# A change to a kernel

A Trainium2 kernel in Tile. Each change is traced through the code before it is run; then its result is given, and at the end why.

## The inputs

From the reference program:

~~~python
D_MODEL = 1024
BATCH = 1
SEQ = 512
DEPTH = 2
HEAD_DIM = 64
ROT_DIM = HEAD_DIM // 4
ROPE_THETA = 500000.0
EPS = 1e-6
Q_BLOCK = 128
A_HEADS = 4
IDX_HEADS = 8
IDX_DIM = 64
INDEX_TOPK = 256
B_HEADS = 4
MOBA_BLOCK = 256
MOBA_TOPK = 3
MOBA_Q_CHUNK = 16
C_HEADS = 4
C_VDIM = 2 * HEAD_DIM
D_FF = 2816
WIDTH_A = A_HEADS * HEAD_DIM
WIDTH_B = B_HEADS * HEAD_DIM
WIDTH_C = C_HEADS * C_VDIM
MIX_WIDTH = WIDTH_A + WIDTH_B + WIDTH_C
IN_SPLITS = (A_HEADS * HEAD_DIM, HEAD_DIM, HEAD_DIM, IDX_HEADS * IDX_DIM, IDX_DIM, IDX_HEADS,
             B_HEADS * HEAD_DIM, B_HEADS * HEAD_DIM, B_HEADS * HEAD_DIM,
             C_HEADS * 2 * HEAD_DIM, C_HEADS * 2 * HEAD_DIM, C_HEADS * C_VDIM,
             D_MODEL, D_MODEL, D_MODEL)
IN_WIDTH = sum(IN_SPLITS)
kernel_name = 'hybrid_dsa_moba_diffattn_macaron'
_drawn_inputs = setup_inputs
def setup_inputs(seed: int = 0) -> dict:
    key = jax.random.key(seed)
    ks = jax.random.split(key, 14)
    x = jax.random.normal(ks[0], (BATCH, SEQ, D_MODEL), jnp.float32)
    offset = jax.random.randint(ks[1], (BATCH, 1), 0, 4096, dtype=jnp.int32)
    positions = (offset + jnp.arange(SEQ, dtype=jnp.int32)[None, :]).astype(jnp.int32)
    norm_g = 1.0 + 0.02 * jax.random.normal(ks[2], (DEPTH, 3, D_MODEL), jnp.float32)
    w_in = jax.random.normal(ks[3], (DEPTH, D_MODEL, IN_WIDTH), jnp.float32) * D_MODEL ** -0.5
    qk_norm_g = 1.0 + 0.02 * jax.random.normal(ks[4], (DEPTH, 6, HEAD_DIM), jnp.float32)
    lambda_params = 0.1 * jax.random.normal(ks[5], (DEPTH, 4, HEAD_DIM), jnp.float32)
    diff_subln_g = 1.0 + 0.02 * jax.random.normal(ks[6], (DEPTH, C_VDIM), jnp.float32)
    w_branch = jnp.concatenate([
        jax.random.normal(ks[7], (DEPTH, WIDTH_A, D_MODEL), jnp.float32) * WIDTH_A ** -0.5,
        jax.random.normal(ks[8], (DEPTH, WIDTH_B, D_MODEL), jnp.float32) * WIDTH_B ** -0.5,
        jax.random.normal(ks[9], (DEPTH, WIDTH_C, D_MODEL), jnp.float32) * WIDTH_C ** -0.5], axis=1)
    w_out = jax.random.normal(ks[10], (DEPTH, D_MODEL, D_MODEL), jnp.float32) * D_MODEL ** -0.5
    ffn_w_gate = jax.random.normal(ks[11], (DEPTH, 2, D_MODEL, D_FF), jnp.float32) * D_MODEL ** -0.5
    ffn_w_up = jax.random.normal(ks[12], (DEPTH, 2, D_MODEL, D_FF), jnp.float32) * D_MODEL ** -0.5
    ffn_w_down = jax.random.normal(ks[13], (DEPTH, 2, D_FF, D_MODEL), jnp.float32) * D_FF ** -0.5
    return {'x': x, 'positions': positions, 'norm_g': norm_g, 'w_in': w_in, 'qk_norm_g': qk_norm_g,
            'lambda_params': lambda_params, 'diff_subln_g': diff_subln_g, 'w_branch': w_branch,
            'w_out': w_out, 'ffn_w_gate': ffn_w_gate, 'ffn_w_up': ffn_w_up, 'ffn_w_down': ffn_w_down}
def setup_inputs(seed=0):
    import zlib
    import numpy as np
    out = dict(_drawn_inputs(seed))
    spreads = {}
    factors = {'qk_norm_g': 3.599, 'diff_subln_g': 4.379}
    for name, (base, spread) in spreads.items():
        noise = np.random.default_rng([zlib.crc32(name.encode()), seed]).standard_normal(out[name].shape)
        drawn = base * np.exp(spread * noise) if base else spread * noise
        out[name] = __import__('jax').numpy.asarray(drawn.astype(out[name].dtype))
    for name, factor in factors.items():
        out[name] = (out[name] * factor).astype(out[name].dtype)
    return out
~~~

## The kernel

This version passes the check below. Parts that the changes do not touch are left out, as marked.

~~~python
import itertools
import math
from collections import deque
from contextlib import ExitStack, contextmanager, nullcontext
import numpy as np
import concourse.bass as bass
import concourse.tile as tile
from concourse import mybir
from concourse.masks import make_identity
from concourse._compat import with_exitstack
F32 = mybir.dt.float32
F32R = mybir.dt.float32r
BF16 = mybir.dt.bfloat16
I32 = mybir.dt.int32
AF = mybir.ActivationFunctionType
ALU = mybir.AluOpType
AX = mybir.AxisListType
P = 128
T = 512
NT = T // P
D = 1024
KD = D // P
DFF = 2816
NF = DFF // P
DEPTH = 2
HD = 64
EPS = 1e-6
TOPK = 128
NEG = -1e30
TAKEN = -3e38
WCOLS = 1024
SLOTS = 52
T1 = 3
P0 = 4
P1 = 2
PT = 6
ST = 2
RAW = 4
QL = 4
HL = 4
BANKS = {"mm": 2, "sc": 3, "tr": 3}
WARM = 9
RATE = 1
PICKS = 0.36
LAG_I, LAG_N = 4, 7
LAG_S, LAG_H = 4, 3
LAG_T, LAG_C, LAG_V = 3, 5, 2
AHEAD = 4
FF_PARTS = [4, 4, 4, 4, 6]
PLAIN = 4
H2 = T // 2
Q4 = KD // 2
INV_FREQ = [float.fromhex(h) for h in (
    "0x1.0000000000000p+0", "0x1.8d275e0000000p-3", "0x1.3411900000000p-5", "0x1.ddee9c0000000p-8",
    "0x1.72ba440000000p-10", "0x1.1f91f00000000p-12", "0x1.be21880000000p-15", "0x1.5a0f4e0000000p-17")]
_SPLITS = [256, 64, 64, 512, 64, 8, 256, 256, 256, 512, 512, 512, 1024, 1024, 1024]
_OFF = np.cumsum([0] + _SPLITS)
QA, KA, VA, QI, KI, WI, QB, KB, VB, QC, KC, VC, GA, GB, GC = [
    np.arange(_OFF[i], _OFF[i + 1]) for i in range(15)]
GROUPS = {
    "qi": QI,
    "ki": np.concatenate([KI, VB, WI]),
    "b": np.concatenate([QB, KB]),
    "c0": np.concatenate([QC[:256], KC[:256]]),
    "vc": VC,
    "c1": np.concatenate([QC[256:], KC[256:]]),
    "a": np.concatenate([QA, KA, VA]),
}
@with_exitstack
def trunk_kernel(ctx, tc, xt_in, pos_in, ng_in, wgu, wdn, wgrp, wgate, wbr_s, wbr_c, wo, qkg_in, lam_in, subg_in, out):
    nc = tc.nc
    V, S, G, PE = nc.vector, nc.scalar, nc.gpsimd, nc.tensor
    const = ctx.enter_context(tc.tile_pool(name="const", bufs=1))
    big = ctx.enter_context(tc.tile_pool(name="big", bufs=1))
    wp = ctx.enter_context(tc.tile_pool(name="wp", bufs=1))
    tmp = ctx.enter_context(tc.tile_pool(name="tmp", bufs=2))
    phase = []
    sm = ctx.enter_context(tc.tile_pool(name="sm", bufs=3))
    ps = ctx.enter_context(tc.tile_pool(name="ps", bufs=1, space=bass.MemoryType.PSUM))
    dram = ctx.enter_context(tc.tile_pool(name="dram", bufs=1, space=bass.MemoryType.DRAM))
    _n = [0]
    def nm(s):
        _n[0] += 1
        return f"{s}_{_n[0]}"
    def bank(tag="mm"):
        return ps.tile([P, 512], F32, tag=tag, name=nm(tag), bufs=BANKS[tag])
    def slot(dt=F32, tag="h", cols=512):
        return big.tile([P, cols], dt, tag=tag, name=nm(tag), bufs=SLOTS)
    def temp(tag, dt=F32, cols=512, bufs=2):
        return (phase[-1] if tag in ("p0", "p1", "pt", "e", "u") else tmp).tile([P, cols], dt, tag=tag, name=nm(tag), bufs=bufs)
    zeros = tmp.tile([P, T], BF16, name="zeros", tag="t2", bufs=2)
    V.memset(zeros, 0.0)
    idle = bank("tr")
    for _ in range(WARM):
        PE.matmul(idle, zeros[:, :P], zeros, start=True, stop=True)
    ident = const.tile([P, P], F32, name="ident")
    make_identity(nc, ident)
    ident_r = const.tile([P, P], F32R, name="ident_r")
    V.tensor_copy(ident_r, ident)
    one = const.tile([P, 1], F32, name="one")
    V.memset(one, 1.0)
    ones = const.tile([P, P], F32R, name="ones")
    V.tensor_copy(ones, one.to_broadcast([P, P]))
    mean_col = const.tile([P, 1], F32, name="mean_col")
    V.memset(mean_col, 1.0 / D)
    neghalf = const.tile([P, 16], F32, name="neghalf")
    V.memset(neghalf, -0.5)
    causal = const.tile([P, 512], BF16, name="causal")
    V.memset(causal, 0.0)
    G.affine_select(out=causal[:, 384:], in_=causal[:, 384:], compare_op=ALU.is_ge, fill=NEG, base=0,
                    pattern=[[-1, P]], channel_multiplier=1)
    ng = const.tile([P, DEPTH * 3 * KD], F32, name="ng")
    nc.scalar.dma_start(ng, ng_in)
    qkg = const.tile([P, DEPTH * 6, HD], F32, name="qkg")
    subg = const.tile([P, DEPTH], F32, name="subg")
    x = [slot() for _ in range(KD)]
    warm = const.tile([P, 1], F32, name="warm")
    S.activation(warm, mean_col, AF.Silu)
    lam_init = [0.8 - 0.6 * math.exp(-0.3 * l) for l in range(DEPTH)]
    neg_lam = const.tile([P, DEPTH], F32, name="neg_lam")
    rc = const.tile([P, NT, 16], F32, name="rc")
    rs = const.tile([P, NT, 16], F32, name="rs")
    def tables_loads():
        lp = phase[-1].tile([P, DEPTH, 4, HD], F32, name="lp", tag="e", bufs=2)
        posi = const.tile([P, NT], I32, name="posi")
        nc.scalar.dma_start(qkg, bass.AP(tensor=qkg_in.tensor, offset=qkg_in.offset,
                                         ap=[[0, P], [1, DEPTH * 6 * HD]]))
        nc.scalar.dma_start(lp, bass.AP(tensor=lam_in.tensor, offset=lam_in.offset,
                                        ap=[[0, P], [1, DEPTH * 4 * HD]]))
        nc.scalar.dma_start(posi, pos_in)
        nc.scalar.dma_start(subg, subg_in)
        return lp, posi
    def tables(lp, posi):
        V.tensor_scalar(qkg[:, 0::2, :], qkg[:, 0::2, :], HD ** -0.5, None, op0=ALU.mult)
        lprod = tmp.tile([P, DEPTH, 2, HD], F32, name="lprod", tag="t1", bufs=T1)
        for l in range(DEPTH):
            V.tensor_tensor(lprod[:, l], lp[:, l, 0::2, :], lp[:, l, 1::2, :], op=ALU.mult)
        lsum = const.tile([P, DEPTH, 2], F32, name="lsum")
        V.reduce_sum(lsum, lprod, axis=AX.X)
        lexp = const.tile([P, DEPTH, 2], F32, name="lexp")
# ... lines 141 to 145 left out
        posf = const.tile([P, NT, 1], F32, name="posf")
        V.tensor_copy(posf.rearrange("p t o -> p (t o)"), posi)
        invf = const.tile([P, 1, 8], F32, name="invf")
        for i, f in enumerate(INV_FREQ):
            V.memset(invf[:, :, i:i + 1], f)
        ang = const.tile([P, NT, 8], F32, name="ang")
        kk = const.tile([P, NT, 8], F32, name="kk")
        V.tensor_tensor(ang, posf.to_broadcast([P, NT, 8]), invf.to_broadcast([P, NT, 8]), op=ALU.mult)
# ... lines 154 to 157 left out
        c1, c2 = 25 / 4, 17 / 512
# ... lines 159 to 171 left out
    def behind(ins):
        traced = nc.cur_bb.bb.instructions
        start = len(traced)
        yield
        for i in nc.cur_bb.bb.instructions[start:]:
            tc.add_manual_dep(i, ins.name,
                              mybir.DependencyInfo(mybir.DependencyClass.NoSync, mybir.DependencyReason.DATA),
                              reason="behind")
    def load_w(src, cols, pieces=1):
        raw = wp.tile([P, WCOLS], F32, tag="raw", name=nm("raw"), bufs=RAW)
        hi = wp.tile([P, WCOLS], F32R, tag="hi", name=nm("hi"), bufs=HL)
        lo = wp.tile([P, WCOLS], F32R, tag="lo", name=nm("lo"), bufs=HL)
        for i in range(pieces):
            sl = slice(i * cols // pieces, (i + 1) * cols // pieces)
            nc.sync.dma_start(raw[:, sl], src[:, sl])
            S.activation(hi[:, sl], raw[:, sl], AF.Copy)
            V.tensor_tensor(lo[:, sl], raw[:, sl], hi[:, sl].bitcast(F32), op=ALU.subtract)
        return hi, lo
    def mm3(o, ah, al, bh, bl, first, last, onto=False):
        PE.matmul(o, ah, bl, start=first, stop=False, skip_group_check=onto)
        PE.matmul(o, ah, bh, start=False, stop=False, skip_group_check=onto)
        last_mm[0] = PE.matmul(o, al, bh, start=False, stop=last, skip_group_check=onto)
        return last_mm[0]
    last_mm = [None]
    class Norm:
        def __init__(self, idx):
            self.idx = idx
            self.h, self.l = {}, {}
            self.ops = {j: [] for j in range(1, 8)}
            self.acc = temp("acc", bufs=1)
            self.squared = 0
            self.stages = [self.mean_square, self.broadcast]
            self.tag = "tr" if idx % 3 == 1 else "mm"
        def gain(self, c):
            return ng[:, self.idx * KD + c:self.idx * KD + c + 1]
        def fold(self, i):
            L, R = slice(0, H2), slice(H2, T)
# ... lines 209 to 230 left out
        def chunk(self, c, xc, squares=True):
            h, l = slot(F32R), slot(F32R)
            S.activation(h, xc, AF.Copy, scale=self.gain(c))
            V.scalar_tensor_tensor(l, xc, self.gain(c), h.bitcast(F32), op0=ALU.mult, op1=ALU.subtract)
            self.h[c], self.l[c] = h, l
            if squares:
                self.square(xc)
        def square(self, xc):
            if self.squared == 0:
                S.activation(self.acc, xc, AF.Square)
            else:
                sq = temp("t0")
                S.activation(sq, xc, AF.Square)
                V.tensor_tensor(self.acc, self.acc, sq, op=ALU.add)
            self.squared += 1
        def advance(self, mm):
            if self.stages:
                with behind(mm.ins):
                    stage = self.stages.pop(0)
                    stage()
                    if stage == self.mean_square:
                        self.diagonals()
        def mean_square(self):
            p = bank(self.tag)
            for t in range(NT):
                PE.matmul(p[:, t:t + 1], self.acc[:, t * P:(t + 1) * P], mean_col, start=True, stop=True)
            ms = sm.tile([P, NT], F32, name=nm("ms"), tag="ms")
            V.tensor_scalar(ms, p[:, :NT], EPS, None, op0=ALU.add)
            self.rn = sm.tile([P, NT, 1], F32, name=nm("rn"), tag="rn")
            G.tensor_tensor(self.rn.rearrange("p t o -> p (t o)"), ms, neghalf[:, :NT], op=ALU.pow)
        def diagonals(self):
            parts = sm.tile([P, 2, NT, 1], F32R, name=nm("rnp"), tag="rnp", bufs=1)
            V.tensor_copy(parts[:, 0], self.rn)
            V.tensor_tensor(parts[:, 1], self.rn, parts[:, 0].bitcast(F32), op=ALU.subtract)
            self.dg = [tmp.tile([P, T], F32R, tag=tag, name=nm("dg"), bufs=b) for tag, b in (("t1", T1), ("t2", 2))]
            for e, dg in enumerate(self.dg):
                V.tensor_tensor(dg.rearrange("p (t q) -> p t q", t=NT), ident_r[:, None, :].bitcast(F32).to_broadcast([P, NT, P]),
                                parts[:, e].bitcast(F32).to_broadcast([P, NT, P]), op=ALU.mult)
        def broadcast(self):
            pb = bank(self.tag)
            for e, dg in enumerate(self.dg):
                PE.matmul(pb, ones, dg, start=e == 0, stop=e == 1)
            self.rb = temp("rb", bufs=1)
            S.activation(self.rb, pb, AF.Copy)
    class Split:
        def __init__(self, tiles, src):
            self.tiles, self.src = tiles, src
            self.h = self.l = None
        def hi(self):
            self.h, self.l = self.tiles()
            S.activation(self.h, self.src, AF.Copy)
        def lo(self):
            V.tensor_tensor(self.l, self.src, self.h.bitcast(F32), op=ALU.subtract)
        def at(self, i):
            sl = slice(i * P, (i + 1) * P)
            return self.h[:, sl], self.l[:, sl]
    @contextmanager
    def in_order():
        traced = nc.cur_bb.bb.instructions
        start = len(traced)
        yield
        last = {}
        for i in traced[start:]:
            if i.engine in last:
                tc.add_manual_dep(i, last[i.engine].name,
                                  mybir.DependencyInfo(mybir.DependencyClass.NoSync, mybir.DependencyReason.DATA),
                                  reason="in order")
            last[i.engine] = i
    def raw_w():
        return wp.tile([P, WCOLS], F32, tag="raw", name=nm("raw"), bufs=RAW)
    def wide(cols=WCOLS):
        return lambda: tuple(wp.tile([P, WCOLS], F32R, tag=t, name=nm(t), bufs=HL)[:, :cols] for t in ("hi", "lo"))
    def quarter():
        return tuple(phase[-1].tile([P, 512], F32R, tag=t, name=nm(t), bufs=QL) for t in ("qhi", "qlo"))
    def hidden():
        return slot(F32R), slot(F32R)
    L, R = slice(0, H2), slice(H2, T)
    class Plain:
        def __init__(self, n, src, pieces=1):
            self.n = n
            raws = [raw_w(), raw_w()]
            self.g, self.u = (Split(wide(), r) for r in raws)
            for p in range(pieces):
                sl = slice((pieces - 1 - p) * WCOLS // pieces, (pieces - p) * WCOLS // pieces)
                for j, r in enumerate(raws):
                    nc.sync.dma_start(r[:, sl], src[:, j * WCOLS + sl.start:j * WCOLS + sl.stop])
            self.early, self.mid, self.defer, self.rest = [self.g], [], [self.u], []
        def sums(self):
            pass
        def load_rest(self):
            pass
        def mm(self, to, w, k, order):
            return mm3(to, *w.at(k // 2 + (0 if k % 2 else Q4)), self.n.h[k], self.n.l[k], k == order[0], k == order[-1])
        def banks(self):
            self.pg, self.pu = bank("tr"), bank("sc")
        def parts(self, to, w):
            def part(j):
                for k in (2 * j, 2 * j + 1):
                    self.mm(to, w, k, range(KD))
            return [lambda j=j: part(j) for j in range(4)]
        def first(self):
            self.banks()
            return self.parts(self.pg, self.g)
        def second(self):
            return self.parts(self.pu, self.u)
        def left(self): pass
        def right(self): pass
        def early_u(self): pass
        def late_u(self): pass
        def scaled(self):
            self.e = temp("t0")
            V.tensor_tensor(self.e, self.pg, self.n.rb, op=ALU.mult)
        def silu(self):
            self.s = temp("t1", bufs=T1)
            S.activation(self.s, self.e, AF.Silu)
        def half(self):
            V.tensor_tensor(self.s, self.s, self.n.rb, op=ALU.mult)
            self.hf = temp("t2")
        def done(self):
            V.tensor_tensor(self.hf, self.pu, self.s, op=ALU.mult)
            self.out = Split(hidden, self.hf)
    class Folded(Plain):
        def __init__(self, n, src):
            self.n = n
            ph = phase[-1]
            self.r0 = raw_w()
            self.sa = ph.tile([P, WCOLS], F32, tag="sa", name=nm("sa"), bufs=2)
            self.src = src
            nc.sync.dma_start(self.sa, src[:, 512:1536])
            nc.sync.dma_start(self.r0, src[:, :WCOLS])
            for j in (1, 0):
                G.dma_start(self.sa[:, j * 512:(j + 1) * 512], src[:, 1536:], accum_op=ALU.add)
            self.a1, self.s31 = Split(wide(), self.r0), Split(wide(), self.sa)
        def load_rest(self):
            a22 = phase[-1].tile([P, 512], F32, tag="a22", name=nm("a22"), bufs=2)
            nc.sync.dma_start(a22, self.src[:, 1024:1536])
            self.a22 = Split(quarter, a22)
        def sums(self):
            sb = phase[-1].tile([P, WCOLS], F32, tag="sb", name=nm("sb"), bufs=1)
            V.tensor_tensor(sb[:, :512], self.r0[:, 512:], self.sa[:, 512:], op=ALU.add)
            V.tensor_tensor(sb[:, 512:], self.r0[:, :512], sb[:, :512], op=ALU.add)
            self.s2, self.s4 = Split(quarter, sb[:, :512]), Split(quarter, sb[:, 512:])
            self.early, self.mid, self.defer, self.rest = [self.a1], [self.s2], [self.s31, self.s4], [self.a22]
        def product(self, j, to, first):
            w, at = {1: (self.a1, 4), 2: (self.a1, 0), 3: (self.s4, 0), 4: (self.a22, 0), 5: (self.s31, 4),
                     6: (self.s2, 0), 7: (self.s31, 0)}[j]
            for i in range(Q4):
                mm3(to, *w.at(at + i), *self.n.ops[j][i], first and i == 0, i == Q4 - 1, not first)
        def first(self):
            self.q, self.o = bank("sc"), bank("tr")
            ql, o = self.q[:, L], self.o
            return [lambda: self.product(1, ql, True), lambda: self.product(2, o[:, L], True), lambda: self.product(6, ql, False)]
        def second(self):
            ql, o = self.q[:, L], self.o
            return [lambda: self.product(5, o[:, R], True), lambda: self.product(7, ql, False),
                    lambda: self.product(3, o[:, R], False), lambda: self.product(4, ql, False)]
        def left(self):
            self.e = phase[-1].tile([P, T], F32, tag="e", name=nm("e"), bufs=2)
            S.activation(self.e[:, L], self.q[:, L], AF.Copy)
        def right(self):
            S.activation(self.e[:, R], self.q[:, L], AF.Copy)
        def early_u(self):
            self.up = phase[-1].tile([P, H2], F32, tag="u", name=nm("u"), bufs=2)
            S.activation(self.up, self.o[:, R], AF.Copy)
        def late_u(self):
            V.tensor_tensor(self.up, self.q[:, L], self.up, op=ALU.add)
        def scaled(self):
            V.tensor_tensor(self.e, self.e, self.o, op=ALU.add)
            V.tensor_tensor(self.e, self.e, self.n.rb, op=ALU.mult)
        def half(self):
            V.scalar_tensor_tensor(self.s, self.s, -1.0, self.n.rb, op0=ALU.mult, op1=ALU.mult)
            self.hf = temp("t2")
            V.tensor_tensor(self.hf[:, R], self.up, self.s[:, R], op=ALU.mult)
        def done(self):
            V.tensor_tensor(self.hf[:, L], self.q[:, L], self.s[:, L], op=ALU.mult)
            self.out = Split(hidden, self.hf)
    def x_from(src, c, queue=nc.sync):
        queue.dma_start(x[c], src[:, c, :])
        return x[c]
    def ffn(l, half, n, nxt, aside=None, x_src=None):
        with in_order():
            ffn_steps(l, half, n, nxt, aside, x_src)
    def ffn_steps(l, half, n, nxt, aside, x_src):
# ... lines 414 to 418 left out
        def load(i):
            if i < NF and i not in chunks:
                chunks[i] = (Plain(n, wgu[l, half, i], 2 if cold and i == 0 else 1) if i < plain
                             else Folded(n, wgu[l, half, i]))
        def down_w(p, ds):
            cols = FF_PARTS[p] * P
            r = raw_w()
            for j, d in enumerate(ds):
                nc.sync.dma_start(r[:, j * cols:(j + 1) * cols], wdn[l, half, d, :, starts[p] * P:ends[p] * P])
            return Split(wide(cols * len(ds)), r[:, :cols * len(ds)])
        def down(o, w, at, p, ks):
            for k in ks:
                c = chunks[starts[p] + k].out
                mm3(o, *w.at(at * FF_PARTS[p] + k), c.h, c.l, k == 0, k == FF_PARTS[p] - 1)
        def residual(o, d):
            V.scalar_tensor_tensor(x[d], o, 0.5, x[d], op0=ALU.mult, op1=ALU.add)
        plan = {starts[p + 1] + 1 + t: (p, (2 * t, 2 * t + 1)) for p in range(len(FF_PARTS) - 1) for t in range(4)}
        downs = {}
        def load_down(i):
            if i in plan:
                downs[i] = down_w(*plan[i])
# ... lines 440 to 473 left out
        for i in range(1 if cold else 0, NF + 1):
# ... lines 475 to 485 left out
            if i == NF:
                os_ = [bank(), bank()]
                fa = deque([lambda j=j: down(os_[0], ws[0], 0, last, (2 * j, 2 * j + 1)) for j in range(2)])
            def pe(units):
                if units:
                    units.popleft()()
            def act(chunk, stage):
                if chunk:
                    getattr(chunk, stage)()
# ... lines 495 to 609 left out
    def mixer(l, n, nxt, aside):
# ... lines 611 to 615 left out
        def per_tile(cols):
            n_ = 512 // cols
            tiles = [slot() for _ in range(NT // n_)]
            return lambda t: tiles[t // n_][:, (t % n_) * cols:(t % n_ + 1) * cols]
        def project(name, tiles=range(NT)):
            w_cols = len(GROUPS[name])
            kk_ = 2
            ws = []
            for k in range(0, KD, kk_):
                ws.append(load_w(wgrp[l, :, goff[name] + k * w_cols:goff[name] + (k + kk_) * w_cols], kk_ * w_cols))
            for t in tiles:
                o = bank()
                for k in range(KD):
                    wh, wl = ws[k // kk_]
                    sl = slice((k % kk_) * w_cols, (k % kk_ + 1) * w_cols)
                    xh, xl = n.h[k][:, t * P:(t + 1) * P], n.l[k][:, t * P:(t + 1) * P]
                    PE.matmul(o[:, :w_cols], xl, wh[:, sl], start=k == 0, stop=False)
                    PE.matmul(o[:, :w_cols], xh, wh[:, sl], start=False, stop=False)
                    last_dense[0] = PE.matmul(o[:, :w_cols], xh, wl[:, sl], start=False, stop=k == KD - 1)
                    if k % 2 and k < KD - 1:
                        yield t, None
                yield t, o
        def rope(v, t, nh):
            a = sm.tile([P, 8, 16], F32, name=nm("ra"), tag="ra", bufs=2)
            b = sm.tile([P, 8, 16], F32, name=nm("rb_"), tag="rb_", bufs=2)
            ct = rc[:, t:t + 1, :].to_broadcast([P, nh, 16])
            G.tensor_tensor(a[:, :nh], v[:, :, :16], ct, op=ALU.mult)
            s0 = rs[:, t:t + 1, :8].to_broadcast([P, nh, 8])
            s1 = rs[:, t:t + 1, 8:].to_broadcast([P, nh, 8])
            G.tensor_tensor(b[:, :nh, :8], v[:, :, 8:16], s0, op=ALU.mult)
            G.tensor_tensor(b[:, :nh, 8:], v[:, :, :8], s1, op=ALU.mult)
            G.tensor_tensor(v[:, :, :16], a[:, :nh], b[:, :nh], op=ALU.add)
        def normed(o, t, spec):
            nh = sum(s[1] for s in spec)
            v = temp("t1", bufs=T1).rearrange("p (h d) -> p h d", d=HD)
            S.activation(v[:, :nh], o[:, :nh * HD].rearrange("p (h d) -> p h d", d=HD), AF.Copy, scale=n.rn[:, t, :])
            sq = temp("t0")
            S.activation(sq[:, :nh * HD].rearrange("p (h d) -> p h d", d=HD), v[:, :nh], AF.Square)
            ss = sm.tile([P, 8, 1], F32, name=nm("ss"), tag="ss")
            V.reduce_sum(ss[:, :nh, 0], sq[:, :nh * HD].rearrange("p (h d) -> p h d", d=HD), axis=AX.X)
            V.tensor_scalar(ss[:, :nh, 0], ss[:, :nh, 0], 1.0 / HD, EPS, op0=ALU.mult, op1=ALU.add)
            G.tensor_tensor(ss[:, :nh, 0], ss[:, :nh, 0], neghalf[:, :nh], op=ALU.pow)
            def scaled():
                V.tensor_tensor(v[:, :nh], v[:, :nh], ss[:, :nh].to_broadcast([P, nh, HD]), op=ALU.mult)
                h0 = 0
                for row, hn in spec:
                    G.tensor_tensor(v[:, h0:h0 + hn], v[:, h0:h0 + hn],
                                    qkg[:, row:row + 1, :].to_broadcast([P, hn, HD]), op=ALU.mult)
                    h0 += hn
                rope(v[:, :nh], t, nh)
            defer(LAG_S, scaled)
            return v
        last_dense = [None]
        late = []
        def defer(steps, fn):
            late.append([steps, fn])
        def tick():
            for e in late:
                e[0] -= 1
            due = [e for e in late if e[0] <= 0]
            late[:] = [e for e in late if e[0] > 0]
            with behind(last_dense[0].ins):
                for _, fn in due:
                    fn()
        def to_heads(v, nh, t, dst, lag, done):
            s = phase[-1].tile([P, 8, 2, HD], F32R, tag="st", name=nm("st"), bufs=ST)
            def split():
                S.activation(s[:, :nh, 0, :], v[:, :nh], AF.Copy)
                V.tensor_tensor(s[:, :nh, 1, :], v[:, :nh], s[:, :nh, 0, :].bitcast(F32), op=ALU.subtract)
                defer(LAG_H, turn)
            def turn():
                ps_ = [bank("tr") for _ in range(0, nh, 4)]
                for h in range(nh):
                    PE.transpose(ps_[h // 4][:, h % 4 * P:(h % 4 + 1) * P].bitcast(F32R),
                                 s[:, h].rearrange("p a d -> p (a d)"), ident_r)
                for h in sorted(range(nh), key=lambda h: (h % 4, h)):
                    nc.any.tensor_copy(dst[h][:, t * P:(t + 1) * P], ps_[h // 4][:, h % 4 * P:(h % 4 + 1) * P])
                done[0] += 1
            defer(lag, split)
        def swapped(src):
            d = slot(F32R)
            nc.sync.dma_start(d[:HD, :].bitcast(F32), src[HD:, :].bitcast(F32))
            nc.sync.dma_start(d[HD:, :].bitcast(F32), src[:HD, :].bitcast(F32))
            return d
        def scores(q, k1, k2, i):
            o = bank("sc")[:, :(i + 1) * P]
            ql = q[:, i * P:(i + 1) * P]
            PE.matmul(o, ql, k2[:, :(i + 1) * P], start=True, stop=False)
            PE.matmul(o, ql, k1[:, :(i + 1) * P], start=False, stop=True)
            return o
        def softmax_parts(q, k1, k2, i, mask, tag):
            o = scores(q, k1, k2, i)
            w = (i + 1) * P
            mx = sm.tile([P, 1], F32, name=nm("mx"), tag="mx", bufs=4)
            pr = temp(tag, bufs={"p0": P0, "p1": P1}[tag])
            V.tensor_tensor_reduce(out=pr[:, :w], in0=o, in1=mask, scale=-1.0, scalar=-TAKEN,
                                   op0=ALU.add, op1=ALU.min, accum_out=mx)
            den = sm.tile([P, 1], F32, name=nm("den"), tag="den", bufs=4)
            S.activation(pr[:, :w], pr[:, :w], AF.Exp, scale=-1.0, bias=mx, accum_out=den)
            return pr, den
        def turned(pr, i, then, lag):
            w = (i + 1) * P
            def turn():
                p = bank("tr")
                for j in range(i + 1):
                    PE.transpose(p[:, j * P:(j + 1) * P], pr[:, j * P:(j + 1) * P], ident)
                pt = temp("pt", bufs=PT)
                nc.any.tensor_copy(pt[:, :w], p[:, :w])
                then(pt)
            defer(lag, turn)
        def weighted(pr, i, v, then, lag):
            def values(pt):
                o = bank("tr")[:, :P]
                for j in range(i + 1):
                    PE.matmul(o, pt[:, j * P:(j + 1) * P], v(j), start=j == 0, stop=j == i)
                then(o)
            turned(pr, i, lambda pt: defer(LAG_V, lambda: values(pt)), lag)
        def weighted_pair(prs, i, vs, then, lag, held):
            pts = []
            def values():
                o = bank("tr")[:, :2 * P]
                for c, (i_, pts_) in enumerate(held):
                    for j in range(i_ + 1):
                        for e in range(2):
                            PE.matmul(o[e * HD:(e + 1) * HD, c * P:(c + 1) * P], vs[e](j), pts_[e][:, j * P:(j + 1) * P],
                                      start=j == 0, stop=j == i_)
                held.clear()
                then(o)
            def collect(pt):
                pts.append(pt)
                if len(pts) == 2:
                    held.append((i, pts))
                    if i % 2:
                        defer(LAG_V, values)
            for pr in prs:
                turned(pr, i, collect, lag)
        base = l * 6
        qis = [slot(F32R) for _ in range(8)]
        kis = [slot(F32R)]
        vb = per_tile(256)
        wi = sm.tile([P, NT, 8], F32, name=nm("wi"), tag="wi", bufs=1)
        va = phase[-1].tile([P, NT, HD], F32, tag="va", name=nm("va"), bufs=1)
        def dense_qi():
            for t, o in project("qi", range(1, NT)):
                if o is None:
                    yield True
                    continue
                n.advance(last_dense[0])
                v = temp("t1", bufs=T1).rearrange("p (h d) -> p h d", d=HD)
                S.activation(v, o.rearrange("p (h d) -> p h d", d=HD), AF.Copy, scale=n.rn[:, t, :])
                rope(v, t, 8)
                to_heads(v, 8, t, qis, LAG_I, ready["i"])
                yield True
        def dense_ki():
            for t, o in project("ki"):
                if o is None:
                    yield True
                    continue
                v = temp("t1", bufs=T1).rearrange("p (h d) -> p h d", d=HD)
                S.activation(v[:, 0], o[:, :HD], AF.Copy, scale=n.rn[:, t, :])
                rope(v[:, :1], t, 1)
                to_heads(v, 1, t, kis, LAG_I, ready["i"])
                S.activation(vb(t), o[:, 64:320], AF.Copy, scale=n.rn[:, t, :])
                V.tensor_scalar(wi[:, t, :], o[:, 320:328], n.rn[:, t, :], 512 ** -0.5, op0=ALU.mult, op1=ALU.mult)
                yield True
        ready = {k: [0] for k in ("i", "b", "c0", "c1", "a")}
        def dense_qk(name, rows, qs, ks):
            for t, o in project(name):
                if o is None:
                    yield True
                    continue
                v = normed(o, t, [(base + rows[0], 4), (base + rows[1], 4)])
                to_heads(v, 8, t, qs + ks, LAG_N, ready[name])
                yield True
        def dense_vc():
            for t, o in project("vc"):
                if o is None:
                    yield True
                    continue
                S.activation(vc(t), o, AF.Copy, scale=n.rn[:, t, :])
                yield True
        def dense_a():
            for t, o in project("a"):
                if o is None:
                    yield True
                    continue
                v = normed(o, t, [(base + 0, 4), (base + 1, 1)])
                to_heads(v, 5, t, qa + ka, LAG_N, ready["a"])
                S.activation(va[:, t, :], o[:, 320:384], AF.Copy, scale=n.rn[:, t, :])
                yield True
        units = {"a": 0, "b": 0, "c": 0}
        def causal_mask(i):
            return causal[:, 512 - (i + 1) * P:]
        iscore = []
        masks = [causal_mask(0)]
        def index_scores():
            ki2 = swapped(kis[0])
            for i in range(1, NT):
                w = (i + 1) * P
                acc = slot()
                for h in range(8):
                    o = scores(qis[h], kis[0], ki2, i)
                    r = temp("t2")
                    S.activation(r[:, :w], o, AF.Relu)
                    V.scalar_tensor_tensor(acc[:, :w], r[:, :w], wi[:, i, h:h + 1],
                                           causal[:, 512 - w:] if h == 0 else acc[:, :w], op0=ALU.mult, op1=ALU.add)
                    yield 1
                iscore.append(acc)
        def choose():
            for i in range(1, NT):
                w = (i + 1) * P
                acc = iscore[i - 1]
                for _ in range(TOPK // 8):
                    m8 = sm.tile([P, 8], F32, name=nm("m8"), tag="m8", bufs=4)
                    V.max(out=m8, in_=acc[:, :w])
                    V.match_replace(out=acc[:, :w], in_to_replace=m8, in_values=acc[:, :w], imm_value=TAKEN)
                    yield True
                mk = phase[-1].tile([P, w], BF16, tag=f"mask{i}", name=nm("mask"), bufs=1)
                V.tensor_scalar(mk, acc[:, :w], -2e38, NEG, op0=ALU.is_gt, op1=ALU.mult)
                masks.append(mk)
        def attend(name, qs, ks, k2s, mask, v, on):
            for pair in range(2):
                heads = 2 * pair, 2 * pair + 1
                if k2s is None:
                    k2 = {h: swapped(ks[h]) for h in heads}
                else:
                    if not k2s:
                        k2s.append(swapped(ks[0]))
                    k2 = {h: k2s[0] for h in heads}
                hi, lo = on[pair]
                held = []
                for i in range(NT):
                    prs = []
                    for h in heads:
                        pr, den = softmax_parts(qs[h], ks[h], k2[h], i, mask(i), "p0")
                        rd = sm.tile([P, 1], F32, name=nm("rd"), tag="rd", bufs=4)
                        V.reciprocal(rd, den)
                        V.tensor_scalar(pr[:, :(i + 1) * P], pr[:, :(i + 1) * P], rd, None, op0=ALU.mult)
                        prs.append(pr)
                        if h % 2 == 0:
                            yield 2
                    def split(o, hi=hi[:, (i - 1) * P:(i + 1) * P], lo=lo[:, (i - 1) * P:(i + 1) * P]):
                        S.activation(hi, o, AF.Copy)
                        V.tensor_tensor(lo, o, hi.bitcast(F32), op=ALU.subtract)
                        units[name] += 4
                    weighted_pair(prs, i, [lambda j, h=h: v(j, h) for h in heads], split, LAG_T, held)
                    yield 2
        def attend_c(qs, ks, half, on):
            for hh in range(2):
                h = 2 * half + hh
                k2 = [swapped(ks[2 * hh]), swapped(ks[2 * hh + 1])]
                for i in range(NT):
                    w = (i + 1) * P
                    p0, d0 = softmax_parts(qs[2 * hh], ks[2 * hh], k2[0], i, causal_mask(i), "p0")
                    yield 2
                    p1, d1 = softmax_parts(qs[2 * hh + 1], ks[2 * hh + 1], k2[1], i, causal_mask(i), "p1")
                    f = sm.tile([P, 1], F32, name=nm("f"), tag="f")
                    V.reciprocal(f, d1)
                    V.scalar_tensor_tensor(f, f, neg_lam[:, l:l + 1], d0, op0=ALU.mult, op1=ALU.mult)
                    r0 = sm.tile([P, 1], F32, name=nm("r0"), tag="r0", bufs=8)
                    V.reciprocal(r0, d0)
                    V.scalar_tensor_tensor(p0[:, :w], p1[:, :w], f, p0[:, :w], op0=ALU.mult, op1=ALU.add)
                    weighted(p0, i, lambda j, h=h: vc(j)[:, h * P:(h + 1) * P],
                             lambda o, to=on[hh][:, i * P:(i + 1) * P], r0=r0: sub_norm(o, to, r0), LAG_C)
                    yield 2
        def sub_norm(o, to, r0):
            V.tensor_scalar(to, o, r0, None, op0=ALU.mult)
            sq = temp("t0")
            ss = sm.tile([P, 1], F32, name=nm("css"), tag="css")
            S.activation(sq[:, :P], to, AF.Square, accum_out=ss)
            V.tensor_scalar(ss, ss, 1.0 / P, EPS, op0=ALU.mult, op1=ALU.add)
            G.tensor_tensor(ss, ss, neghalf[:, :1], op=ALU.pow)
            V.tensor_scalar(to, to, ss, 1.0 - lam_init[l], op0=ALU.mult, op1=ALU.mult)
            units["c"] += 1
        def chain(*gens):
            for g in gens:
                yield from g
        qb, kb = [slot(F32R) for _ in range(4)], [slot(F32R) for _ in range(4)]
        qc0, kc0 = [slot(F32R) for _ in range(4)], [slot(F32R) for _ in range(4)]
        qc1, kc1 = [slot(F32R) for _ in range(4)], [slot(F32R) for _ in range(4)]
        qa, ka = [slot(F32R) for _ in range(4)], [slot(F32R)]
        vc = per_tile(512)
        on_a, on_b = [[(slot(F32R), slot(F32R)) for _ in range(2)] for _ in range(2)]
        on_c = [slot() for _ in range(4)]
        def channels(on, scale):
            res = []
            for tl in on:
                p = bank("tr")
                for t in range(NT):
                    PE.transpose(p[:, t * P:(t + 1) * P], tl[:, t * P:(t + 1) * P], ident)
                h, lo = slot(F32R), slot(F32R)
                S.activation(h, p, AF.Copy, scale=scale)
                V.scalar_tensor_tensor(lo, p, scale, h.bitcast(F32), op0=ALU.mult, op1=ALU.subtract)
                res.append((h, lo))
            return res
        m = []
        def gate(b, d, dst):
            w = load_w(wgate[l, d, b], WCOLS)
            o = bank()
            for k in range(KD):
                last_dense[0] = mm3(o, w[0][:, k * P:(k + 1) * P], w[1][:, k * P:(k + 1) * P], n.h[k], n.l[k],
                                    k == 0, k == KD - 1)
                if k % 2 and k < KD - 1:
                    yield True
            V.tensor_tensor(dst, o, n.rb, op=ALU.mult)
            S.activation(dst, dst, AF.Tanh, scale=0.5)
        def product(b, d, g):
# ... lines 923 to 933 left out
            else:
                V.scalar_tensor_tensor(g, g, 1.0, o, op0=ALU.add, op1=ALU.mult)
                G.tensor_tensor(m[d], m[d], g, op=ALU.add)
        def gated(b):
            for d in range(KD):
                g = temp("t2")
                yield from gate(b, d, g)
                yield True
                product(b, d, g)
                yield True
        ga = [slot() for _ in range(KD)]
        def gates_ahead(ds):
            for d in ds:
                yield from gate(0, d, ga[d])
                yield True
        wy = {}
        outs = {}
        def finished(b):
            if b not in outs:
                outs[b] = (lambda: on_a, lambda: on_b, lambda: channels(on_c, subg[:, l:l + 1]))[b]()
            return outs[b]
        always = lambda: True
        dense = [(always, dense_qi()), (always, dense_ki()), (always, dense_qk("b", (2, 3), qb, kb)),
                 (always, dense_vc()), (always, dense_qk("c0", (4, 5), qc0, kc0)),
                 (lambda: units["b"] == 16, dense_qk("c1", (4, 5), qc1, kc1)), (lambda: 1 in outs, gated(1)),
                 (always, dense_a()), (lambda: 2 in outs, gated(2)), (lambda: 2 in outs, gates_ahead(range(AHEAD)))]
        picks = choose()
        ka2 = []
        work = deque([
            (lambda: ready["i"][0] == 2 * NT - 1, index_scores()),
            (lambda: ready["b"][0] == NT,
             attend("b", qb, kb, None, causal_mask, lambda j, h: vb(j)[:, h * HD:(h + 1) * HD], on_b)),
            (lambda: ready["c0"][0] == NT, attend_c(qc0, kc0, 0, on_c[:2])),
            (lambda: ready["c1"][0] == NT, attend_c(qc1, kc1, 1, on_c[2:])),
            (lambda: ready["a"][0] == NT and len(masks) == NT,
             attend("a", qa, ka * 4, ka2, lambda i: masks[i], lambda j, h: va[:, j, :], on_a)),
        ])
        credit = turns = 0
        while dense or work or late:
            if last_dense[0] is not None:
                tick()
                for b, name in ((1, "b"), (2, "c")):
                    if units[name] == 16 and b not in outs:
                        with behind(last_dense[0].ins):
                            finished(b)
            credit = min(credit + RATE, 1)
            with behind(last_dense[0].ins) if last_dense[0] else nullcontext():
                while work and credit > 0 and work[0][0]():
                    u = next(work[0][1], None)
                    if u is None:
                        work.popleft()
                    else:
                        credit -= u
                if len(iscore) >= len(masks):
                    turns += PICKS
                    while turns >= 1:
# ... lines 990 to 1021 left out
    def stage(name):
        with tc.tile_pool(name=name, bufs=1) as pool:
            phase.append(pool)
            yield
            phase.pop()
    for l in range(DEPTH):
        n1, n2 = Norm(3 * l + 1), Norm(3 * l + 2)
        n3 = Norm(3 * l + 3) if l + 1 < DEPTH else None
        aside = dram.tile([P, KD, T], F32, name=nm("aside"))
# ... lines 1031 to 1063 left out
_ORDER = ["xt", "pos", "ng", "wgu", "wdn", "wgrp", "wgate", "wbr_s", "wbr_c", "wo", "qkg", "lam", "subg"]
def kernel(**inputs):
# ... lines 1066 to 1070 left out
    for name in _ORDER:
        v = np.ascontiguousarray(arrays[name])
        feed[f"in_{name}"] = v
        args.append(nc.dram_tensor(f"in_{name}", v.shape, mybir.dt.from_np(v.dtype), kind="ExternalInput").ap())
    out = nc.dram_tensor("out_xt", (P, KD, T), F32, kind="ExternalOutput").ap()
# ... lines 1076 to 1081 left out
~~~

## The check

Each version is built for the chip and then run in the instruction-level simulator with its race detector on. The run must end, and the outputs must be finite and agree with the reference within bounds. A version can fail by a data race, a semaphore race, a deadlock, NaN or inf, wrong values, a read of memory that it has not written, or a refusal by the build. The simulator fills memory that was never written with NaN and refuses most reads of bytes that still belong to an earlier tile. Tile gives a tile its slot at its first write; tiles of one tag take their slots in the order in which the code first writes them, while other ready work may be reordered; a deadlock over slots is found when the kernel is built. The race detector takes semaphore waits and drains, with what follows from them, as order. Queue order serves between TensorE's matmuls and transposes, except in the row-tile case below; on another engine it does not order a compute instruction's write after an earlier compute instruction's read, whatever the distance. It also counts as data races, when nothing orders them, two engines on one PSUM bank and 32-partition quadrant, reads included; two matmuls from different row tiles of one tiling mode into one bank and quadrant; and two Pool instructions in which different Q7 cores both read or both write the same 16 partitions, the cores being counted from each operand's start partition. A wait on an engine's compute instruction covers its earlier compute instructions. Most reads of SBUF or PSUM bytes last written under another tensor's name are refused, padding included.

## Change 1, to the kernel above

~~~diff
--- before.py
+++ after.py
@@ -34,7 +34,7 @@
 P0 = 4
 P1 = 2
 PT = 6
-ST = 2
+HV = 6
 RAW = 4
 QL = 4
 HL = 4
@@ -43,7 +43,7 @@
 RATE = 1
 PICKS = 0.36
 LAG_I, LAG_N = 4, 7
-LAG_S, LAG_H = 4, 3
+LAG_S = 4
 LAG_T, LAG_C, LAG_V = 3, 5, 2
 AHEAD = 4
 FF_PARTS = [4, 4, 4, 4, 6]
@@ -95,8 +95,6 @@
         PE.matmul(idle, zeros[:, :P], zeros, start=True, stop=True)
     ident = const.tile([P, P], F32, name="ident")
     make_identity(nc, ident)
-    ident_r = const.tile([P, P], F32R, name="ident_r")
-    V.tensor_copy(ident_r, ident)
     one = const.tile([P, 1], F32, name="one")
     V.memset(one, 1.0)
     ones = const.tile([P, P], F32R, name="ones")
@@ -264,7 +262,7 @@
             V.tensor_tensor(parts[:, 1], self.rn, parts[:, 0].bitcast(F32), op=ALU.subtract)
             self.dg = [tmp.tile([P, T], F32R, tag=tag, name=nm("dg"), bufs=b) for tag, b in (("t1", T1), ("t2", 2))]
             for e, dg in enumerate(self.dg):
-                V.tensor_tensor(dg.rearrange("p (t q) -> p t q", t=NT), ident_r[:, None, :].bitcast(F32).to_broadcast([P, NT, P]),
+                V.tensor_tensor(dg.rearrange("p (t q) -> p t q", t=NT), ident[:, None, :].to_broadcast([P, NT, P]),
                                 parts[:, e].bitcast(F32).to_broadcast([P, NT, P]), op=ALU.mult)
         def broadcast(self):
             pb = bank(self.tag)
@@ -647,7 +645,7 @@
             G.tensor_tensor(v[:, :, :16], a[:, :nh], b[:, :nh], op=ALU.add)
         def normed(o, t, spec):
             nh = sum(s[1] for s in spec)
-            v = temp("t1", bufs=T1).rearrange("p (h d) -> p h d", d=HD)
+            v = head_rows()
             S.activation(v[:, :nh], o[:, :nh * HD].rearrange("p (h d) -> p h d", d=HD), AF.Copy, scale=n.rn[:, t, :])
             sq = temp("t0")
             S.activation(sq[:, :nh * HD].rearrange("p (h d) -> p h d", d=HD), v[:, :nh], AF.Square)
@@ -677,21 +675,24 @@
             with behind(last_dense[0].ins):
                 for _, fn in due:
                     fn()
-        def to_heads(v, nh, t, dst, lag, done):
-            s = phase[-1].tile([P, 8, 2, HD], F32R, tag="st", name=nm("st"), bufs=ST)
-            def split():
-                S.activation(s[:, :nh, 0, :], v[:, :nh], AF.Copy)
-                V.tensor_tensor(s[:, :nh, 1, :], v[:, :nh], s[:, :nh, 0, :].bitcast(F32), op=ALU.subtract)
-                defer(LAG_H, turn)
-            def turn():
-                ps_ = [bank("tr") for _ in range(0, nh, 4)]
-                for h in range(nh):
-                    PE.transpose(ps_[h // 4][:, h % 4 * P:(h % 4 + 1) * P].bitcast(F32R),
-                                 s[:, h].rearrange("p a d -> p (a d)"), ident_r)
-                for h in sorted(range(nh), key=lambda h: (h % 4, h)):
-                    nc.any.tensor_copy(dst[h][:, t * P:(t + 1) * P], ps_[h // 4][:, h % 4 * P:(h % 4 + 1) * P])
-                done[0] += 1
-            defer(lag, split)
+        def head_rows():
+            return phase[-1].tile([P, 8, HD], F32, tag="hv", name=nm("hv"), bufs=HV)
+        def to_heads(vs, nh, dst, lag, done):
+            t0, t1 = min(vs) * P, (max(vs) + 1) * P
+            def turn(h):
+                both = h + 1 < nh
+                o = bank("tr")
+                for t, v in vs.items():
+                    PE.transpose(o[:HD * (1 + both), t * P:(t + 1) * P], v[:, h:h + 1 + both].rearrange("p a d -> p (a d)"), ident)
+                rows = slice(0, HD), slice(HD, P)
+                for e in range(1 + both):
+                    S.activation(dst[h + e][rows[e], t0:t1], o[rows[e], t0:t1], AF.Copy)
+                for e in range(1 + both):
+                    V.tensor_tensor(dst[h + e][rows[1 - e], t0:t1], o[rows[e], t0:t1], dst[h + e][rows[e], t0:t1].bitcast(F32),
+                                    op=ALU.subtract)
+                done[0] += 1 + both
+            for h in range(0, nh, 2):
+                defer(lag + h // 2, lambda h=h: turn(h))
         def swapped(src):
             d = slot(F32R)
             nc.sync.dma_start(d[:HD, :].bitcast(F32), src[HD:, :].bitcast(F32))
@@ -756,36 +757,43 @@
         wi = sm.tile([P, NT, 8], F32, name=nm("wi"), tag="wi", bufs=1)
         va = phase[-1].tile([P, NT, HD], F32, tag="va", name=nm("va"), bufs=1)
         def dense_qi():
+            vs = {}
             for t, o in project("qi", range(1, NT)):
                 if o is None:
                     yield True
                     continue
                 n.advance(last_dense[0])
-                v = temp("t1", bufs=T1).rearrange("p (h d) -> p h d", d=HD)
+                v = vs[t] = head_rows()
                 S.activation(v, o.rearrange("p (h d) -> p h d", d=HD), AF.Copy, scale=n.rn[:, t, :])
                 rope(v, t, 8)
-                to_heads(v, 8, t, qis, LAG_I, ready["i"])
+                if t == NT - 1:
+                    to_heads(vs, 8, qis, LAG_I, ready["i"])
                 yield True
         def dense_ki():
+            vs = {}
+            kv = slot()[:, :NT * HD].rearrange("p (t d) -> p t d", d=HD)
             for t, o in project("ki"):
                 if o is None:
                     yield True
                     continue
-                v = temp("t1", bufs=T1).rearrange("p (h d) -> p h d", d=HD)
+                v = vs[t] = kv[:, t:t + 1]
                 S.activation(v[:, 0], o[:, :HD], AF.Copy, scale=n.rn[:, t, :])
-                rope(v[:, :1], t, 1)
-                to_heads(v, 1, t, kis, LAG_I, ready["i"])
+                rope(v, t, 1)
+                if t == NT - 1:
+                    to_heads(vs, 1, kis, LAG_I, ready["i"])
                 S.activation(vb(t), o[:, 64:320], AF.Copy, scale=n.rn[:, t, :])
                 V.tensor_scalar(wi[:, t, :], o[:, 320:328], n.rn[:, t, :], 512 ** -0.5, op0=ALU.mult, op1=ALU.mult)
                 yield True
         ready = {k: [0] for k in ("i", "b", "c0", "c1", "a")}
         def dense_qk(name, rows, qs, ks):
+            vs = {}
             for t, o in project(name):
                 if o is None:
                     yield True
                     continue
-                v = normed(o, t, [(base + rows[0], 4), (base + rows[1], 4)])
-                to_heads(v, 8, t, qs + ks, LAG_N, ready[name])
+                vs[t] = normed(o, t, [(base + rows[0], 4), (base + rows[1], 4)])
+                if t == NT - 1:
+                    to_heads(vs, 8, qs + ks, LAG_N, ready[name])
                 yield True
         def dense_vc():
             for t, o in project("vc"):
@@ -794,13 +802,16 @@
                     continue
                 S.activation(vc(t), o, AF.Copy, scale=n.rn[:, t, :])
                 yield True
+        rows_a = {}
         def dense_a():
+            vs = rows_a
             for t, o in project("a"):
                 if o is None:
                     yield True
                     continue
-                v = normed(o, t, [(base + 0, 4), (base + 1, 1)])
-                to_heads(v, 5, t, qa + ka, LAG_N, ready["a"])
+                vs[t] = normed(o, t, [(base + 0, 4), (base + 1, 1)])
+                if t == NT - 1:
+                    to_heads(vs, 5, qa + ka, LAG_N, ready["a"])
                 S.activation(va[:, t, :], o[:, 320:384], AF.Copy, scale=n.rn[:, t, :])
                 yield True
         units = {"a": 0, "b": 0, "c": 0}
@@ -955,17 +966,17 @@
         always = lambda: True
         dense = [(always, dense_qi()), (always, dense_ki()), (always, dense_qk("b", (2, 3), qb, kb)),
                  (always, dense_vc()), (always, dense_qk("c0", (4, 5), qc0, kc0)),
-                 (lambda: units["b"] == 16, dense_qk("c1", (4, 5), qc1, kc1)), (lambda: 1 in outs, gated(1)),
+                 (lambda: units["b"] == 16 and len(rows_a) in (0, NT), dense_qk("c1", (4, 5), qc1, kc1)), (lambda: 1 in outs, gated(1)),
                  (always, dense_a()), (lambda: 2 in outs, gated(2)), (lambda: 2 in outs, gates_ahead(range(AHEAD)))]
         picks = choose()
         ka2 = []
         work = deque([
-            (lambda: ready["i"][0] == 2 * NT - 1, index_scores()),
-            (lambda: ready["b"][0] == NT,
+            (lambda: ready["i"][0] == 9, index_scores()),
+            (lambda: ready["b"][0] == 8,
              attend("b", qb, kb, None, causal_mask, lambda j, h: vb(j)[:, h * HD:(h + 1) * HD], on_b)),
-            (lambda: ready["c0"][0] == NT, attend_c(qc0, kc0, 0, on_c[:2])),
-            (lambda: ready["c1"][0] == NT, attend_c(qc1, kc1, 1, on_c[2:])),
-            (lambda: ready["a"][0] == NT and len(masks) == NT,
+            (lambda: ready["c0"][0] == 8, attend_c(qc0, kc0, 0, on_c[:2])),
+            (lambda: ready["c1"][0] == 8, attend_c(qc1, kc1, 1, on_c[2:])),
+            (lambda: ready["a"][0] == 5 and len(masks) == NT,
              attend("a", qa, ka * 4, ka2, lambda i: masks[i], lambda j, h: va[:, j, :], on_a)),
         ])
         credit = turns = 0
~~~

### Trace

1. The hunks in order:
   - Constants: `ST`, `LAG_H` go; `HV = 6` arrives.
   - `ident_r` goes; `diagonals` reads `ident`.
   - `normed` takes `v` from `head_rows()`, tag `hv`, [128,8,64] F32, 2048 B, six slots.
   - `to_heads` takes a dict of row tiles and turns head pairs: F32 transposes into a `tr` bank, then ScalarE hi and VectorE lo.
   - `dense_qi`, `dense_ki`, `dense_qk`, `dense_a` call it once, at `t == NT - 1`; `dense_ki` uses one big slot `kv`.
   - `rows_a` gates c1; the `work` thresholds become 9, 8, 8, 8, 5.

2. Does any printed line still use `ident_r`, `ST` or `LAG_H`? The two users of `ident_r` are both rewritten, and `ident` comes from `make_identity`, F32. `ST` and `LAG_H` stood only in the old `to_heads`. The partly omitted functions are not printed in full.

3. Transpose shapes. For h=0, `v[:, 0:2]` becomes [128,128], output `o[:128, t*P:(t+1)*P]`, all F32 like the `turned` transposes. For the lone head (nh=1, or h=4 of 5), [128,64] goes to `o[:64]`. Four blocks of 512 B fill one 2 KiB bank. A transpose overwrites, so a later `start` clearing bits does no harm.

4. Is every read column written? For qi, t is 1..3, so `t0 = 128`, `t1 = 512`, and only those columns of `o` are read. Columns 0..127 of `qis` stay unwritten, but `index_scores` starts at i=1. `kis` has t 0..3, so `swapped(kis[0])` finds hi on rows 0..63 and lo on 64..127, both complete.

5. Odd heads now hold lo below and hi above. Do scores survive? In b and c, q and k of a head have the same parity (indices h and 4+h). In qi and a, the key has even parity. For an odd query, `k1` then gives lo·hi + hi·lo and `k2` gives lo·lo + hi·hi. The two matmuls still sum all four products, so the values agree.

6. The lo subtraction: output rows 64..127, inputs `o[0:64]` (PSUM) and `dst[0:64]` (SBUF). One input is PSUM and both start at the same partition. The Trainium skill's PSUM page limits a VectorE instruction to one PSUM tensor input, met here, and its VectorE page puts the hang on two SBUF inputs in different quadrants, which this is not. The shifted output start only makes instructions held. F32R writes go to SBUF, so no PSUM write rule applies.

7. ScalarE and VectorE both read bank `o`. The V of e=0 reads rows 0..63 while the S of e=1 reads 64..127, which are different quadrants. Within one e, V waits for the hi that S wrote. Across pairs the tiles differ, and where they share a bank Tile orders the engines on it.

8. Deferred order: `scaled` fires at lag 4, the turns at 7, 8, 9, 10, so the last tile's rope is traced before its transpose. `lambda h=h` binds h. Counts: qi 4×2 and ki 1 give 9; eight heads give 8; five give 2+2+1 = 5. The thresholds match.

9. `hv` slots, with one dense step per iteration (that choice lies in omitted lines). A tile takes four steps. qi ends at 12, its turns are at 16..19; ki ends at 28; b's fourth tile, the seventh of the tag, is at 44. b's turns are 51..54, and c0's third and fourth tiles come at 72 and 76. c0 ends at 76, turns 83..86; a's third tile, which needs c0's first slot, is at 88. Each release is traced before the write that needs it.

10. When does c1 become ready? ki is turned at 32, so 24 index units take 32..55. Attention b issues at 56, 58, ..., 86, then lags 3 and 2 put `units["b"] == 16` at 91. Dense a, if nothing cuts in, covers 77..92, so three of its rows exist. Could c1 cut in and demand `hv` slots held by a? `len(rows_a) in (0, NT)` refuses it at 3.

11. Yet `1 in outs` is true by then and `gated(1)` stands before `dense_a`. If the omitted chooser takes the first ready entry, gates are traced before a's last two steps. a holds weight slots: at step 14 its last tile has read k=0..3, so `ws[0]` and `ws[1]` are free, and two of four `hi` slots serve the gates. The remaining matmuls of a need no new bank, since theirs was first written at step 13, and no gate result. They can be issued ahead, after which `ws[2]` and `ws[3]` release. The other `mm` bank serves the gates meanwhile. No cycle on this count.

12. That margin is thin: should an exhausted generator cost an iteration, the signal would come at 92 with two rows done. a's last tile would then need a bank ordered after the gates' banks, while the gates need a's weight slots. That would be a deadlock; the omitted chooser decides it.

13. Space, from the printed mixer tags: `p0` 8192, `p1` 4096, `pt` 12288, `va` 1024, masks 2304, plus `hv` 12288 for `st` 8192, give 40192 B against 36096. The FFN tags `sa` 8192, `a22` 4096, `sb` 4096, `e` 4096, `u` 2048, `qhi` and `qlo` 16384 give 38912. The printed peak therefore grows by 1280, less 512 for `ident_r`: 768 B. The total cannot be formed with parts omitted. `kv` takes one of 52 big slots and is done by iteration 32, before the later crowding.

14. Weighing: operands, layout, counts and written bytes all close. The riskiest new thing is the long hold on `hv` rows with c1 or gates cutting into a; the `rows_a` test and the counts of steps 9 and 11 close it, subject to the unseen chooser. A deadlock at build is the leading alternative, then space. The forecast is a pass.

Verdict before the run: it passes the check (chance of passing: 69 in 100).

### Result

The version passed the check. It also gave the right result on a Trainium2 chip.

## Why change 1 passed

A near version deadlocked:

~~~text
DeadlockException: Deadlock detected!
Tile mm_1204_5848 (needed by I-5849, InstMatmult from kernel.py::189) is waiting for a slot of tag 'mm' of pool 'ps' (bufs=2); all of that tag's slots are held by mm_1091_5441, mm_1176_5750.
Tile hv_1195_5826 (needed by I-5827, InstActivation from kernel.py::649) is waiting for a slot of tag 'hv' of pool 'mix0' (bufs=6); all of that tag's slots are held by hv_1033_5204, hv_1058_5312, hv_1083_5415, hv_1125_5568, hv_1148_5651, hv_1170_5733.
[cut]
~~~

From that version to this one:

~~~diff
--- before.py
+++ after.py
@@ -803,6 +803,7 @@
                 S.activation(vc(t), o, AF.Copy, scale=n.rn[:, t, :])
                 yield True
+        rows_a = {}
         def dense_a():
-            vs = {}
+            vs = rows_a
             for t, o in project("a"):
                 if o is None:
@@ -966,5 +967,5 @@
         dense = [(always, dense_qi()), (always, dense_ki()), (always, dense_qk("b", (2, 3), qb, kb)),
                  (always, dense_vc()), (always, dense_qk("c0", (4, 5), qc0, kc0)),
-                 (lambda: units["b"] == 16, dense_qk("c1", (4, 5), qc1, kc1)), (lambda: 1 in outs, gated(1)),
+                 (lambda: units["b"] == 16 and len(rows_a) in (0, NT), dense_qk("c1", (4, 5), qc1, kc1)), (lambda: 1 in outs, gated(1)),
                  (always, dense_a()), (lambda: 2 in outs, gated(2)), (lambda: 2 in outs, gates_ahead(range(AHEAD)))]
         picks = choose()
~~~

The weak point is the six `hv` slots. Attention a's rows are freed only by turns deferred after its fourth row (`if t == NT - 1:`). Suppose c1 starts while a holds three rows: 3 + 3 fill all six slots. C1's fourth row then needs a slot that only a's turns free, and those follow a's fourth row, later in code order. `len(rows_a) in (0, NT)`, fed by `vs = rows_a`, keeps c1 out at one to three rows. At zero, a holds no row, and c1 stands before `dense_a` in the list, so it runs its four rows first if the omitted chooser takes the first ready entry; at four, a's turns are already deferred.

The near version had only `units["b"] == 16` and a local `vs = {}`. Its message shows `hv_1195_5826`, from `normed`, waiting on six held `hv` tiles. Likely `hv_1033_5204`, `hv_1058_5312` and `hv_1083_5415` are a's rows, the next three are c1's, and `mm_1091_5441` is the open bank of a's fourth tile; the message does not name the owners. The deciding rule, that a tag's tiles are first written in code order, is the checker's stated one; the message shows two waits of the resulting deadlock and is cut before the rest.

The trace in hindsight. The forecast was right. Step 10 decided it: a's first three tiles fall at 80, 84 and 88, and `units["b"] == 16` comes at 91, so three rows exist and the new test refuses c1. The near version's message fits that count. The slot counts of step 9 and the sums of step 13 (40192, 36096, 38912, a growth of 768 B) recount correctly. Steps 9 to 12 rest on the omitted chooser. The pass settles that whatever the omitted chooser lets cut into a gives no cycle in this build and that space suffices; step 12's two-row deadlock is not met here, and as a separate case is not run.

To carry over. When a change holds several tiles of one tag until a group is complete, count the slots with every other generator of that tag entering mid-group, and find the condition that keeps it out until the group has none or all of its tiles.
